# Reordering the end of the last down-projection: final two weight units run token half by token half, one split into idle normalisation storage, with the first half's final norm interleaved

A Trainium2 kernel in raw Bass, reviewed for correctness before it was run.

## The reference

~~~python
import math
import jax, jax.numpy as jnp
from jax import lax
import numpy as np
D_MODEL = 2048
BATCH = 1
SEQ = 256
DEPTH = 2
N_DIFF_HEADS = 4
DIFF_HEAD_DIM = 128
DIFF_V_DIM = 2 * DIFF_HEAD_DIM
N_DIFF_MAPS = 2 * N_DIFF_HEADS
Q_BLOCK = 128
N_RET_HEADS = 4
RET_KEY_DIM = 256
RET_V_DIM = 256
RET_CHUNK = 128
ROPE_BASE = 10000.0
NUM_BUCKETS = 32
MAX_DISTANCE = 128
POOL_WINDOWS = (2, 4, 8, 16)
N_POOL_GROUPS = 4
POOL_GROUP_DIM = D_MODEL // N_POOL_GROUPS
D_FF = 5632
CONV_WIDTH = 3
EPS = 1e-6
NEG_INF = -1e30
DIFF_QK_WIDTH = N_DIFF_HEADS * 2 * DIFF_HEAD_DIM
DIFF_V_WIDTH = N_DIFF_HEADS * DIFF_V_DIM
RET_QK_WIDTH = N_RET_HEADS * RET_KEY_DIM
RET_V_WIDTH = N_RET_HEADS * RET_V_DIM
IN_SPLITS = (DIFF_QK_WIDTH, DIFF_QK_WIDTH, DIFF_V_WIDTH,
             RET_QK_WIDTH, RET_QK_WIDTH, RET_V_WIDTH, RET_V_WIDTH)
IN_WIDTH = sum(IN_SPLITS)
MIX_WIDTH = DIFF_V_WIDTH + RET_V_WIDTH
N_PAR_LAYERS = (DEPTH + 1) // 2
N_POOL_LAYERS = DEPTH // 2
kernel_name = "hybrid_diffattn_retention_pool_convffn"
def rms_norm(x, g):
    xf = x.astype(jnp.float32)
    y = xf * lax.rsqrt(jnp.mean(xf * xf, axis=-1, keepdims=True) + EPS)
    return (y * g.astype(jnp.float32)).astype(x.dtype)
def t5_bucket(dist):
    max_exact = NUM_BUCKETS // 2
    is_small = dist < max_exact
    df = jnp.maximum(dist, 1).astype(jnp.float32)
    large = max_exact + (jnp.log(df / max_exact) / math.log(MAX_DISTANCE / max_exact)
                         * (NUM_BUCKETS - max_exact)).astype(jnp.int32)
    large = jnp.minimum(large, NUM_BUCKETS - 1)
    return jnp.where(is_small, dist, large)
def diff_attention(q, k, v, rel_bias, lam, subln, lam_init):
    B, S, _ = q.shape
    H, M, dh = N_DIFF_HEADS, N_DIFF_MAPS, DIFF_HEAD_DIM
    q = q.reshape(B, S, M, dh).transpose(0, 2, 1, 3).astype(jnp.float32) * (dh ** -0.5)
    k = k.reshape(B, S, M, dh).transpose(0, 2, 1, 3).astype(jnp.float32)
    v = v.reshape(B, S, H, DIFF_V_DIM).transpose(0, 2, 1, 3).astype(jnp.float32)
    n_blk = S // Q_BLOCK
    q_blocks = jnp.moveaxis(q.reshape(B, M, n_blk, Q_BLOCK, dh), 2, 0)
    k_pos = jnp.arange(S)
    def block(args):
        blk, qb = args
        q_pos = blk * Q_BLOCK + jnp.arange(Q_BLOCK)
        dist = q_pos[:, None] - k_pos[None, :]
        bias = rel_bias[t5_bucket(jnp.maximum(dist, 0))]
        s = jnp.einsum('bmqd,bmkd->bmqk', qb, k) + jnp.moveaxis(bias, -1, 0).astype(jnp.float32)
        s = jnp.where(dist[None, None] >= 0, s, NEG_INF)
        p = jax.nn.softmax(s, axis=-1).reshape(B, H, 2, Q_BLOCK, S)
        a = p[:, :, 0] - lam * p[:, :, 1]
        return jnp.einsum('bhqk,bhkd->bhqd', a, v)
    o = lax.map(block, (jnp.arange(n_blk), q_blocks))
    o = jnp.moveaxis(o, 0, 2).reshape(B, H, S, DIFF_V_DIM).transpose(0, 2, 1, 3)
    o = rms_norm(o, subln) * (1.0 - lam_init)
    return o.reshape(B, S, DIFF_V_WIDTH)
def rotary(t, cos, sin):
    half = t.shape[-1] // 2
    t1, t2 = t[..., :half], t[..., half:]
    return jnp.concatenate([t1 * cos - t2 * sin, t1 * sin + t2 * cos], axis=-1)
def retention(q, k, v, g):
    B, S, _ = q.shape
    H, DK, DV, C = N_RET_HEADS, RET_KEY_DIM, RET_V_DIM, RET_CHUNK
    q = q.reshape(B, S, H, DK).transpose(0, 2, 1, 3).astype(jnp.float32)
    k = k.reshape(B, S, H, DK).transpose(0, 2, 1, 3).astype(jnp.float32)
    v = v.reshape(B, S, H, DV).transpose(0, 2, 1, 3).astype(jnp.float32)
    pos = jnp.arange(S, dtype=jnp.float32)
    inv_freq = 1.0 / (ROPE_BASE ** jnp.linspace(0.0, 1.0, DK // 2, dtype=jnp.float32))
    ang = pos[:, None] * inv_freq[None, :]
    cos, sin = jnp.cos(ang), jnp.sin(ang)
    q = rotary(q, cos, sin)
    k = rotary(k, cos, sin) * (DK ** -0.5)
    log_g = jnp.log(1.0 - 2.0 ** (-5.0 - jnp.arange(H, dtype=jnp.float32)))
    idx = jnp.arange(C, dtype=jnp.float32)
    rel = idx[:, None] - idx[None, :]
    inner_decay = jnp.where(rel[None] >= 0,
                            jnp.exp(jnp.maximum(rel, 0.0)[None] * log_g[:, None, None]), 0.0)
    q_decay = jnp.exp((idx + 1.0)[None, :] * log_g[:, None])[..., None]
    k_decay = jnp.exp((C - 1.0 - idx)[None, :] * log_g[:, None])[..., None]
    chunk_decay = jnp.exp(C * log_g)[:, None, None]
    n_chunk = S // C
    def to_chunks(t):
        return jnp.moveaxis(t.reshape(B, H, n_chunk, C, t.shape[-1]), 2, 0)
    def step(state, qkv):
        qc, kc, vc = qkv
        scores = jnp.einsum('bhid,bhjd->bhij', qc, kc) * inner_decay
        out = (jnp.einsum('bhij,bhje->bhie', scores, vc)
               + jnp.einsum('bhid,bhde->bhie', qc * q_decay, state))
        state = state * chunk_decay + jnp.einsum('bhjd,bhje->bhde', kc * k_decay, vc)
        return state, out
    state0 = jnp.zeros((B, H, DK, DV), jnp.float32)
    _, o = lax.scan(step, state0, (to_chunks(q), to_chunks(k), to_chunks(v)))
    o = jnp.moveaxis(o, 0, 2).reshape(B, H, S, DV)
    o = o * lax.rsqrt(jnp.mean(o * o, axis=-1, keepdims=True) + EPS)
    o = o.transpose(0, 2, 1, 3).reshape(B, S, RET_V_WIDTH)
    return o * jax.nn.silu(g.astype(jnp.float32))
def parallel_mixer(h, w_in, w_out, rel_bias, lq1, lk1, lq2, lk2, subln, layer_idx):
    proj = jnp.einsum('bsd,de->bse', h, w_in)
    offs = np.cumsum(IN_SPLITS)[:-1].tolist()
    aq, ak, av, rq, rk, rv, rg = jnp.split(proj, offs, axis=-1)
    lam_init = 0.8 - 0.6 * math.exp(-0.3 * layer_idx)
    lam = (jnp.exp(jnp.sum(lq1.astype(jnp.float32) * lk1.astype(jnp.float32)))
           - jnp.exp(jnp.sum(lq2.astype(jnp.float32) * lk2.astype(jnp.float32))) + lam_init)
    a_out = diff_attention(aq, ak, av, rel_bias, lam, subln, lam_init)
    r_out = retention(rq, rk, rv, rg)
    mixed = jnp.concatenate([a_out, r_out], axis=-1).astype(h.dtype)
    return jnp.einsum('bse,ed->bsd', mixed, w_out)
def pool_mixer(h, w_pool, scale):
    B, S, D = h.shape
    hg = h.astype(jnp.float32).reshape(B, S, N_POOL_GROUPS, POOL_GROUP_DIM)
    cs = jnp.cumsum(hg, axis=1)
    t = jnp.arange(1, S + 1, dtype=jnp.float32)
    groups = []
    for gi, w in enumerate(POOL_WINDOWS):
        c = cs[:, :, gi]
        lagged = jnp.pad(c, ((0, 0), (w, 0), (0, 0)))[:, :S]
        count = jnp.minimum(t, float(w))[None, :, None]
        groups.append((c - lagged) / count - hg[:, :, gi])
    pooled = jnp.stack(groups, axis=2).astype(h.dtype)
    y = jnp.einsum('bsgc,gce->bsge', pooled, w_pool).reshape(B, S, D)
    return y * scale
def conv_ffn(h, w_up, conv_w, conv_b, w_down):
    u = jnp.einsum('bsd,df->bsf', h, w_up)
    S = u.shape[1]
    y = conv_b
    for tap in range(CONV_WIDTH):
        shifted = jnp.pad(u, ((0, 0), (tap, 0), (0, 0)))[:, :S]
        y = y + shifted * conv_w[CONV_WIDTH - 1 - tap]
    val, gate = jnp.split(y, 2, axis=-1)
    return jnp.einsum('bsf,fd->bsd', jax.nn.silu(gate) * val, w_down)
def setup_inputs(seed: int = 0) -> dict:
    key = jax.random.key(seed)
    ks = jax.random.split(key, 20)
    f32 = jnp.float32
    nrm = lambda k, shape, s: jax.random.normal(k, shape, f32) * s
    return {
        "x": nrm(ks[0], (BATCH, SEQ, D_MODEL), 1.0),
        "rel_bias": nrm(ks[1], (NUM_BUCKETS, N_DIFF_MAPS), 0.5),
        "mix_norm": 1.0 + nrm(ks[2], (DEPTH, D_MODEL), 0.02),
        "ffn_norm": 1.0 + nrm(ks[3], (DEPTH, D_MODEL), 0.02),
        "final_norm": 1.0 + nrm(ks[4], (D_MODEL,), 0.02),
        "w_in": nrm(ks[5], (N_PAR_LAYERS, D_MODEL, IN_WIDTH), D_MODEL ** -0.5),
        "w_out": nrm(ks[6], (N_PAR_LAYERS, MIX_WIDTH, D_MODEL), MIX_WIDTH ** -0.5),
        "lam_q1": nrm(ks[7], (N_PAR_LAYERS, DIFF_HEAD_DIM), 0.1),
        "lam_k1": nrm(ks[8], (N_PAR_LAYERS, DIFF_HEAD_DIM), 0.1),
        "lam_q2": nrm(ks[9], (N_PAR_LAYERS, DIFF_HEAD_DIM), 0.1),
        "lam_k2": nrm(ks[10], (N_PAR_LAYERS, DIFF_HEAD_DIM), 0.1),
        "diff_subln": 1.0 + nrm(ks[11], (N_PAR_LAYERS, DIFF_V_DIM), 0.02),
        "pool_w": nrm(ks[12], (N_POOL_LAYERS, N_POOL_GROUPS, POOL_GROUP_DIM, POOL_GROUP_DIM), POOL_GROUP_DIM ** -0.5),
        "pool_scale": 1.0 + nrm(ks[13], (N_POOL_LAYERS, D_MODEL), 0.02),
        "w_up": nrm(ks[14], (DEPTH, D_MODEL, 2 * D_FF), D_MODEL ** -0.5),
        "conv_w": nrm(ks[15], (DEPTH, CONV_WIDTH, 2 * D_FF), CONV_WIDTH ** -0.5),
        "conv_b": nrm(ks[16], (DEPTH, 2 * D_FF), 0.01),
        "w_down": nrm(ks[17], (DEPTH, D_FF, D_MODEL), D_FF ** -0.5),
    }
def reference(x, rel_bias, mix_norm, ffn_norm, final_norm, w_in, w_out, lam_q1, lam_k1,
              lam_q2, lam_k2, diff_subln, pool_w, pool_scale, w_up, conv_w, conv_b, w_down):
    for l in range(DEPTH):
        h = rms_norm(x, mix_norm[l])
        if l % 2 == 0:
            i = l // 2
            x = x + parallel_mixer(h, w_in[i], w_out[i], rel_bias, lam_q1[i], lam_k1[i],
                                   lam_q2[i], lam_k2[i], diff_subln[i], l).astype(x.dtype)
        else:
            j = l // 2
            x = x + pool_mixer(h, pool_w[j], pool_scale[j]).astype(x.dtype)
        h = rms_norm(x, ffn_norm[l])
        x = x + conv_ffn(h, w_up[l], conv_w[l], conv_b[l], w_down[l]).astype(x.dtype)
    return rms_norm(x, final_norm)
_drawn_inputs = setup_inputs
def setup_inputs(seed=0):
    import zlib
    import numpy as np
    out = dict(_drawn_inputs(seed))
    spreads = {}
    factors = {'ffn_norm': 3.319,
     'final_norm': 2.865,
     'lam_k1': 3.146,
     'lam_q2': 3.07,
     'diff_subln': 5.341,
     'pool_scale': 4.934,
     'conv_b': 6.905}
    for name, (base, spread) in spreads.items():
        noise = np.random.default_rng([zlib.crc32(name.encode()), seed]).standard_normal(out[name].shape)
        drawn = base * np.exp(spread * noise) if base else spread * noise
        out[name] = __import__('jax').numpy.asarray(drawn.astype(out[name].dtype))
    for name, factor in factors.items():
        out[name] = (out[name] * factor).astype(out[name].dtype)
    return out
~~~

## The kernel before

This version passed the check below.

Parts that the change does not touch are left out, as marked.

~~~python
import math
from contextlib import ExitStack
import concourse.bass as bass
from concourse import mybir
ALU = mybir.AluOpType
ACT = mybir.ActivationFunctionType
AX = mybir.AxisListType
F32 = mybir.dt.float32
F32R = mybir.dt.float32r
P = 128
EPS = 1e-6
LAM_INIT = 0.8 - 0.6 * math.exp(-0.3 * 0)
POOL_WINDOWS = (2, 4, 8, 16)
RAW_SLOTS = 4
WARM_UP = 8
KT = 4
def trunk_kernel(nc, xT, rel_bias, norm_g, w_in, w_out, lam, subln, pool_w, pool_scale,
                 w_up, conv, w_down, bucket_onehot, rot_cos, rot_sin, decay, pool_matrix, ident_in, flip_in, outT):
    D, S = xT.shape
    DT = D // P
    DEPTH = w_up.shape[0]
    FF = w_down.shape[1]
    FT = FF // P
    COLS = KT * P
    PAIRS = FF // COLS
    DN_UNITS = FF // COLS
    DN_GROUPS = D // COLS
    UP_UNITS = D // COLS
    BD = rel_bias.shape[1]
    NB = rel_bias.shape[0]
    SPAN = bucket_onehot.shape[1]
    QK_SCALE = float(P) ** -0.5
    HEAD_V = 256
    GROUPS = [(0, "s"), (1024, "q"), (2048, "t"), (512, "q"), (1536, "q"), (2560, "t"),
              (3072, "q"), (4096, "q"), (5120, "t"), (3584, "q"), (4608, "q"), (5632, "t"),
              (6144, "q"), (6656, "f")]
    NG_IN = len(GROUPS)
    HALF = COLS // 2
    ACCS = [(G, 2 * half, 4 * G + 2 * half, 2) for G, (_, kind) in enumerate(GROUPS) if kind == "f" for half in range(2)]
    ACCS += [(G, 0, 4 * G, 4) for G, (_, kind) in enumerate(GROUPS) if kind != "f"]
    ACCS.sort()
    ACC_AT = {a[2]: i for i, a in enumerate(ACCS)}
    ACC_END = {a[2] + a[3] - 1: i for i, a in enumerate(ACCS)}
    ACC_OUT = [sum(2 if GROUPS[a[0]][1] in "sq" else 1 for a in ACCS[:i + 1]) for i in range(len(ACCS))]
    QUAD_GROUPS = [G for G, (_, kind) in enumerate(GROUPS) if kind == "q"]
    U_IN = 0
    U_OUT = U_IN + NG_IN * 4
    U_UP = [U_OUT + 16, 0]
    U_DN = [U_UP[0] + 8 * PAIRS, 0]
    U_POOL = U_DN[0] + DN_UNITS * DN_GROUPS
    U_UP[1] = U_POOL + 4
    U_DN[1] = U_UP[1] + 8 * PAIRS
    G_OUT = ACC_OUT[-1]
    G_UP = [G_OUT + 4, 0]
    G_DN = [G_UP[0] + 2 * PAIRS, 0]
    G_POOL = G_DN[0] + DN_GROUPS
    G_UP[1] = G_POOL + 4
    G_DN[1] = G_UP[1] + 2 * PAIRS
    DN_USES = [(DN_UNITS - s + RAW_SLOTS - 1) // RAW_SLOTS for s in range(RAW_SLOTS)]
    R_IN = [0] * 4
    R_OUT = [NG_IN] * 4
    R_UP = [[n + 4 for n in R_OUT], None]
    R_DN = [[n + 2 * PAIRS for n in R_UP[0]], None]
    R_POOL = [n + DN_GROUPS * m for n, m in zip(R_DN[0], DN_USES)]
    R_UP[1] = [n + 1 for n in R_POOL]
    R_DN[1] = [n + 2 * PAIRS for n in R_UP[1]]
    H_BASE = [0, DT, 2 * DT, 3 * DT]
    NORM_COLS = [slice(0, S + 2), slice(0, S), slice(S, S + 2), slice(0, S), slice(0, S)]
    SQ_GROUPS = [4, 4, 3, 4, 3]
    SQ_ADDS = [5, 5, 7, 5, 4]
    SQ_BASE = [sum(SQ_ADDS[:n]) for n in range(6)]
    POOL_BANKS = [4, 6, 0, 2]
    ATTN_START = (12, 15, 24, 27)
    RET_START = (39, 42, 47, 49)
    HEAD_INVERT = ((135, 136), (138, 140), (150, 151), (153, 155), (198, 199), (201, 202), (216, 217))
    HEAD_MIX = ((137, 138, 139), (143, 144, 145), (152, 153, 154), (156, 157, 158))
    RET_NORM = (200, 203, 218)
    bounce = nc.dram_tensor("turned_rows", (P, 4 * S), F32, kind="Internal").ap()
    scratch = nc.dram_tensor("bias_strip", (BD, SPAN), F32, kind="Internal").ap()
    TURN = 32
    NEAR = [P + w for w in POOL_WINDOWS]
    ctx = ExitStack()
    with ctx:
        mixer = ExitStack()
        def sb(name, shape, dt=F32, stack=ctx):
            return stack.enter_context(nc.sbuf_tensor(name, shape, dt))
        x = sb("x", [P, DT, S])
        h = sb("h", [P, DT, 2 * S], F32R)
        raw = sb("raw", [P, RAW_SLOTS, KT, COLS])
        hi = sb("hi", [P, KT, COLS], F32R)
        lo = sb("lo", [P, KT, COLS], F32R)
        sqacc = sb("sqacc", [P, 4, S])
        sqt = sb("sqt", [P, 4, S])
# ... lines 94 to 132 left out
        CONSTS = [(relb[0:NB, :], rel_bias), (onehot[:, :], bucket_onehot), (lamv[:, :], lam),
                  (ident[:, :], ident_in), (flip[:, :], flip_in), (sub[:, :], subln)]
        TABLES = [(cos[:, :], rot_cos), (sin[:, :], rot_sin), (dec[:, :, :], decay), (pscale[:, :], pool_scale),
                  (pool_m[:, :, :], pool_matrix), (cw[:, :, :, :], conv)]
        N_CONST = len(CONSTS)
        N_TABLE = len(TABLES)
# ... lines 139 to 143 left out
        ps = ctx.enter_context(nc.psum_tensor("ps", [P, 8, 512], F32))
        def sem(name):
            return ctx.enter_context(nc.semaphore(name))
# ... lines 147 to 244 left out
        quads_f = heads[:, 4:8, :].rearrange("p q e -> p (q e)")
        turned_v = yv[:, :, :].rearrange("p q e -> p (q e)")
        quads_v = yg[:, :, :].rearrange("p q e -> p (q e)")
        turned_m = qb[0][:, :, :].rearrange("p q e -> p (q e)")
        quads_m = qb[1][:, :, :].rearrange("p q e -> p (q e)")
        x_turned_rows = yv[:, :, :].rearrange("p q e -> p (q e)")
        x_tok = x[:, 12:16, :].rearrange("p q e -> p (q e)")
        y_tok = u[:, :, :].rearrange("p (t k) s -> p t (k s)", t=2)
        LAST_BANK = 4 - 4 * ((G_DN[1] + 3) % 2)
        token = [slice(t * P, (t + 1) * P) for t in range(2)]
        RSTD_BANKS = ((5 - LAST_BANK, 3 + LAST_BANK),
                      (2 + LAST_BANK, 4 - LAST_BANK))
        rstd_b = rstd[:, 0:S]
        rstd_2 = rstd_b.unsqueeze(1).to_broadcast([P, 2, S])
        rstd_4 = rstd_b.unsqueeze(1).to_broadcast([P, 4, S])
        def acc_banks(i):
            return ps[:, 2 * (i % 2):2 * (i % 2) + 2, :]
        def by_block(view):
            return view.rearrange("p t (b s) -> p t b s", b=2)
        def mirrored(view):
            return by_block(view)[:, :, :, ::-1]
        def acc_out(i):
            G, t, _, _ = ACCS[i]
            return gate[:, 4 * (G - 12) + t:4 * (G - 12) + t + 2, :]
        def wide_bank(G):
            return 4 - 4 * (G % 2)
        def x_piece(n, kt):
# ... lines 272 to 276 left out
        def _(sp):
            def unit(view, k0, cols, u, slot, first):
                if first is not None:
                    sp.wait_ge(lo_done, first)
                sp.dma_start(raw[:, slot], view[:, k0:k0 + KT, cols]).then_inc(raw_full[slot], 16)
            def tiles(w):
                return w.rearrange("(k p) f -> p k f", p=P)
# ... lines 284 to 294 left out
            for n in range(U_OUT):
                c, kind = GROUPS[n // 4]
                move_quads(n)
                if kind == "f":
                    c += HALF * (n % 4 // 2)
                    sp.wait_ge(lo_done, KT * (n - 3))
                    sp.dma_start(raw[:, n % 4].rearrange("p k (a c) -> p (k a) c", a=2),
                                 win[:, 8 * (n % 2):8 * (n % 2) + 8, c:c + HALF]).then_inc(raw_full[n % 4], 16)
# ... lines 303 to 312 left out
                if n < 2:
                    for kt in range(KT):
                        t = 4 * n + kt
                        if t > 1:
                            sp.dma_start(x[:, t], tiles(xT)[:, t]).then_inc(x_piece(n, kt), 16)
                        sp.dma_start(raw[:, n, kt], win[:, t, c:c + COLS]).then_inc(w_piece(n, kt), 16)
                        if not t:
                            sp.dma_start(x[:, t], tiles(xT)[:, t]).then_inc(x_piece(n, kt), 16)
                    continue
                if n < 4:
                    sp.dma_start(x[:, 4 * n:4 * n + 4], tiles(xT)[:, 4 * n:4 * n + 4]).then_inc(x_in[n], 16)
                    for kt in range(KT):
                        sp.dma_start(raw[:, n, kt], win[:, 4 * n + kt, c:c + COLS]).then_inc(w_piece(n, kt), 16)
                    continue
                unit(win, 4 * (n % 4), slice(c, c + COLS), n, n % 4, KT * (n - 3) if n >= 4 else None)
# ... lines 328 to 392 left out
        def _(pe):
            def wide_unit(n, base, bank, first, last, moving, ready=None, in_rows=None):
                for kt in range(KT):
                    pe.wait_ge(lo_done, base + KT * n + kt + 1)
                    if ready is not None:
                        ready(kt)
# ... lines 399 to 406 left out
                        for row in (0, 2):
                            wide(row)
                            wide(row + 1)
                            narrow(row)
                            mm = narrow(row + 1)
                    else:
                        for m in range(4):
                            wide(m)
                            mm = narrow(m)
                    mm.then_inc(w_used, 1)
            def opening(j):
                return (0, 3) if j == 0 else ()
            def last_unit(n, acc, bank):
                pe.wait_ge(sq_added, SQ_BASE[5])
                pe.wait_ge(evacuated, G_DN[1] + 3)
                for t in range(2):
                    mm = pe.matmul(ps[:, bank, t:t + 1], sqacc[:, 0, token[t]], ones[:, 0:1], start=t == 0, stop=True,
                                   skip_group_check=True)
                mm.then_inc(base_mm, 1)
                for t in range(2):
                    for kt in range(KT):
                        if not t:
                            pe.wait_ge(lo_done, KT * n + kt + 1)
                        k = KT * (DN_UNITS - 1) + kt
                        xh, xl = act[:, k, t * P:(t + 1) * P], act[:, k, S + t * P:S + (t + 1) * P]
                        pe.matmul(acc[:, t, :], xh, hi[:, kt, :], start=False, stop=False, skip_group_check=True)
                        pe.matmul(acc[:, t, :], xh, lo[:, kt, :], start=False, stop=False, skip_group_check=True)
                        mm = pe.matmul(acc[:, t, :], xl, hi[:, kt, :], start=False, stop=kt == KT - 1, skip_group_check=True)
                    mm.then_inc(tail_mm, 1)
            def last_norm(bank, spare_banks):
                for t in range(2):
                    pe.wait_ge(token_rstd, t + 1)
                    for b in spare_banks[t]:
                        pe.matmul(ps[:, b, 0:P], rms[:, 2 + t:3 + t].to_broadcast([P, P]), ident[:, :], start=True,
                                  stop=True, skip_group_check=True).then_inc(rstd_mm, 1)
                    pe.wait_ge(scaler, t + 1)
                    for m in range(4):
                        mm = pe.matmul(ps[:, bank + t, m * P:(m + 1) * P], y_tok[:, t, m * P:(m + 1) * P], yv[:, t, 0:P],
                                       start=m == 0, stop=True, skip_group_check=True)
                    mm.then_inc(columns_mm, 1)
            def half_unit(n, acc, first, last, j):
                for kt in range(KT):
                    pe.wait_ge(lo_done, KT * n + kt + 1)
                    for a in range(2):
                        mv = h[:, 8 * j + 2 * kt + a, :]
                        for m in range(2):
                            c = slice(a * HALF + m * P, a * HALF + (m + 1) * P)
                            pe.matmul(acc[:, m, :], hi[:, kt, c], mv, start=first and kt == 0 and a == 0, stop=False,
                                      skip_group_check=True)
                        for m in range(2):
                            c = slice(a * HALF + m * P, a * HALF + (m + 1) * P)
                            mm = pe.matmul(acc[:, m, S:2 * S], lo[:, kt, c], mv[:, 0:S], start=False,
                                           stop=last and kt == KT - 1 and a == 1, skip_group_check=True)
                    mm.then_inc(w_used, 1)
            def first_unit(n, acc):
                for kt in range(KT):
                    t = KT * n + kt
                    pe.wait_ge(hi_done, t + 1)
                    pe.wait_ge(h_hi, t + 1)
                    for b in range(2):
                        pe.matmul(acc[:, b, :], h[:, t, b * P:(b + 1) * P], hi[:, kt, :], start=t == 0, stop=False,
                                  skip_group_check=True)
                    pe.wait_ge(lo_done, t + 1)
                    for b in range(2):
                        pe.matmul(acc[:, b, :], h[:, t, b * P:(b + 1) * P], lo[:, kt, :], start=False, stop=False,
                                  skip_group_check=True)
                    pe.wait_ge(h_lo, t + 1)
                    for b in range(2):
                        mm = pe.matmul(acc[:, b, :], h[:, t, S + b * P:S + (b + 1) * P], hi[:, kt, :], start=False,
                                       stop=n == 3 and kt == KT - 1, skip_group_check=True)
                    mm.then_inc(w_used, 1)
            def token_unit(n, acc, first, last, j, ready=None, src=h, base=0):
                for kt in range(KT):
                    pe.wait_ge(lo_done, base + KT * n + kt + 1)
                    if ready is not None:
                        ready(kt)
                    for t in range(2):
# ... lines 484 to 488 left out
                        mm = pe.matmul(acc[:, t, :], xl, hi[:, kt, :], start=False, stop=last and kt == KT - 1,
                                       skip_group_check=True)
                    mm.then_inc(w_used, 1)
            def sum_squares(n, bank):
                pe.wait_ge(sq_added, SQ_BASE[n + 1])
                if n != 2:
                    mm = pe.matmul(ps[:, bank, 0:S], ones[:, :], sqacc[:, 0, :], start=True, stop=True,
                                   skip_group_check=True)
                if n in (0, 2):
                    for t in range(2):
                        mm = pe.matmul(ps[:, bank, S + t:S + t + 1], sqacc[:, 0, t * P:(t + 1) * P], ones[:, 0:1],
                                       start=n == 2 and t == 0, stop=True, skip_group_check=True)
                mm.then_inc(norm_sum, 1)
            def scores(a):
                pe.wait_ge(evacuated, 5 * (a // 2) + 4)
# ... lines 504 to 510 left out
                for m in range(2):
# ... lines 512 to 514 left out
                    mm = pe.matmul(ps[:, 4 + m, S:S + P], q[:, t, 0:P], k[:, t, 0:P], start=False, stop=True,
                                   skip_group_check=True)
                mm.then_inc(score_mm, 1)
            def turn(a):
                pe.wait_ge(map2, 2 * (a + 1))
                if a:
                    pe.wait_ge(ssq_kept, a)
                for c in range(3):
                    mm = pe.matmul(ps[:, 6, c * P:(c + 1) * P], am[:, c * P:(c + 1) * P], flip[:, :], start=c == 0,
                                   stop=True, skip_group_check=True)
                mm.then_inc(turned, 1)
            def attend(a):
                pe.wait_ge(turned_sb, a + 1)
# ... lines 528 to 531 left out
                for t in range(2):
# ... lines 533 to 537 left out
                    mm = pe.matmul(o[:, P:2 * P], v[:, 1, c], amT[:, P:2 * P], start=False, stop=True,
                                   skip_group_check=True)
                mm.then_inc(head_mm, 1)
            def head_squares(n):
                pe.wait_ge(sqo_folded, n + 1)
# ... lines 543 to 548 left out
            def ret_scores(r):
# ... lines 550 to 555 left out
                for t in range(2):
# ... lines 557 to 559 left out
                    mm = pe.matmul(ps[:, 4, S:S + P], k[:, i, P:2 * P], q[:, i, P:2 * P], start=False, stop=t == 1,
                                   skip_group_check=True)
                mm.then_inc(rscore_mm, 1)
            def retain(r):
                pe.wait_ge(decayed, 2 * (r + 1))
# ... lines 565 to 567 left out
                for t in range(2):
# ... lines 569 to 571 left out
                    mm = pe.matmul(o[:, P:2 * P], v[:, 1, c], sc[:, 0, S:S + P], start=False, stop=True,
                                   skip_group_check=True)
                mm.then_inc(head_mm, 1)
            def strip_and_lambda():
                pe.wait_ge(c_in, 16 * N_CONST)
# ... lines 577 to 618 left out
            for g in range(4):
                G = G_OUT + g
# ... lines 621 to 633 left out
            for l in range(DEPTH):
                if l == 1:
                    def pool_tokens(g):
# ... lines 637 to 640 left out
                        for m in range(4):
# ... lines 642 to 645 left out
                            mm = pe.matmul(out[:, P:2 * P], z[:, 1, c], pool_m[:, g, S:S + P], start=False, stop=True,
                                           skip_group_check=True)
                        mm.then_inc(pooled_mm, 1)
                    for g in range(4):
                        if g == 0:
# ... lines 651 to 663 left out
                def up(i, first):
                    for gt in range(2):
                        G = G_UP[l] + gt
# ... lines 667 to 674 left out
                            if first and gt == 1 and j == 0:
                                sum_squares(2 * l + 1, wide_bank(G_UP[l]) + 3)
                up(0, True)
                pe.wait_ge(rms_done, 2 * l + 2)
                with pe.Fori(1, PAIRS) as i:
                    up(i, False)
                for g in range(DN_GROUPS):
                    G = G_DN[l] + g
                    pe.wait_ge(evacuated, G - 1)
                    for j in range(DN_UNITS):
                        n, whole = U_DN[l] + DN_UNITS * g + j, j == DN_UNITS - 1
                        pe.wait_ge(act_lo, l * PAIRS + j + 1)
                        if l == 1 and g == DN_GROUPS - 1 and whole:
                            last_unit(n, ps[:, wide_bank(G):wide_bank(G) + 2, :], wide_bank(G + 1))
                        elif l == 1 or g < DN_GROUPS - 1:
                            token_unit(n, ps[:, wide_bank(G):wide_bank(G) + 2, :], j == 0, whole, j, None, act)
                        else:
                            wide_unit(n, 0, wide_bank(G), j == 0, whole, lambda kt: act[:, KT * j + kt, :], None, opening(j))
            last_norm(wide_bank(G_DN[1] + 4) + 2, RSTD_BANKS)
        @block.scalar
        def _(sc_e):
            a_ = nc.scalar
            def w_hi(n, base, slot, uses, between=None):
                sc_e.wait_ge(raw_full[slot], uses)
                for kt in range(KT):
                    if n:
                        sc_e.wait_ge(w_used, base + KT * (n - 1) + kt + 1)
                    a_.activation(hi[:, kt, :], raw[:, slot, kt, :], ACT.Copy).then_inc(hi_done, 1)
                    if between is not None:
                        between(kt)
            def h_one(g, m, gain):
                t = g * 4 + m
                a_.activation(h[:, t, 0:S], x[:, t, :], ACT.Copy, scale=gains[:, gain, t:t + 1]).then_inc(h_hi, 1)
            def h_round(n, g, gain):
                for m in range(4):
                    h_one(g, m, gain)
            def h_spread(g, gain, out):
                def between(kt):
                    if kt == 1:
                        sc_e.wait_ge(evacuated, out)
# ... lines 715 to 722 left out
            def square(n, g):
# ... lines 724 to 728 left out
                a_.activation(dst[:, :, :], x[:, 4 * g:4 * g + 4, :], ACT.Square).then_inc(sq_ready, 1)
            def root(n, bank):
                sc_e.wait_ge(norm_sum, n + 1)
                w = NORM_COLS[n]
                a_.activation(rms[:, w], ps[:, bank, w], ACT.Sqrt, scale=1.0 / D, bias=eps[:, :]).then_inc(rms_done, 1)
            def exps(a):
                sc_e.wait_ge(negmaxed, a + 1)
# ... lines 736 to 740 left out
            def keep_turned(a):
                sc_e.wait_ge(turned, a + 1)
                if a:
                    sc_e.wait_ge(head_mm, a)
                a_.activation(amT[:, :], ps[:, 6, 0:384], ACT.Copy).then_inc(turned_sb, 1)
            def keep_head(n):
                sc_e.wait_ge(head_mm, n + 1)
# ... lines 748 to 750 left out
                a_.activation(heads[:, 2 * i:2 * i + 2, :], ps[:, 7, :].rearrange("p (t s) -> p t s", t=2),
                              ACT.Copy).then_inc(head_kept, 1)
                if n:
                    sc_e.wait_ge(ssq_mm, n)
# ... lines 755 to 760 left out
            def first_half_in(i):
                _, _, n, units = ACCS[i]
                sc_e.wait_ge(w_used, KT * (n + units))
                a_.activation(acc_out(i), acc_banks(i)[:, :, 0:S], ACT.Copy).then_inc(half_in, 1)
            def ret_gate(g):
                sc_e.wait_ge(evacuated, G_OUT - 1 + g)
                a_.activation(gate[:, 4 * g:4 * g + 4, :], gate[:, 4 * g:4 * g + 4, :], ACT.Silu).then_inc(gated_r, 1)
            def mixed_hi(n):
                sc_e.wait_ge(mix_f32, 2 * (n + 1))
                a_.activation(mixed[:, 2 * n:2 * n + 2, 0:S], mt[:, :, :], ACT.Copy).then_inc(mix_hi, 1)
            sc_e.dma_start(gains[:, :, :], norm_g).then_inc(g_in, 16)
            sc_e.dma_start(x[:, 1], xT.rearrange("(k p) s -> p k s", p=P)[:, 1]).then_inc(x_piece(0, 1), 16)
            sc_e.wait_ge(setup, 2)
            a_.activation(spare[:, :], eps[:, :], ACT.Copy)
            for n in range(2):
                for kt in range(KT):
# ... lines 777 to 780 left out
                    if n:
                        sc_e.wait_ge(w_used, kt + 1)
                    a_.activation(hi[:, kt, :], raw[:, n, kt, :], ACT.Copy).then_inc(hi_done, 1)
                    if not n and not kt:
                        sc_e.wait_ge(g_in, 16)
                        sc_e.wait_ge(x_piece(n, kt), 16)
                        h_one(n, kt, 0)
            for n in range(2, 4):
                sc_e.wait_ge(x_in[n], 16)
                for kt in range(KT):
                    h_one(n, kt, 0)
                    sc_e.wait_ge(w_piece(n, kt), 16)
                    sc_e.wait_ge(w_used, KT * (n - 1) + kt + 1)
                    a_.activation(hi[:, kt, :], raw[:, n, kt, :], ACT.Copy).then_inc(hi_done, 1)
            def beside_hi(n):
                def between(kt):
# ... lines 797 to 816 left out
            for n in range(4, U_OUT):
# ... lines 818 to 824 left out
                if n == 7:
                    root(0, 7)
                    sc_e.wait_ge(strip_mm, 1)
                    a_.activation(strip, ps[0:BD, 4, 0:SPAN], ACT.Copy).then_inc(strip_sb, 1)
                    sc_e.wait_ge(strip_sb, 1)
                    sc_e.dma_start(scratch, strip).then_inc(strip_out, 16)
# ... lines 831 to 891 left out
            def act_hi_pair(p, i):
                sc_e.wait_ge(gated, p + 1)
                a_.activation(act[:, bass.ds(i * 4, 4), 0:S], yg[:, :, :], ACT.Copy).then_inc(act_hi, 1)
            sc_e.wait_ge(table_in, 16 * N_TABLE)
            for l in range(DEPTH):
                if l == 1:
                    def project_out(g, ts=range(2)):
                        sc_e.wait_ge(w_used, KT * (U_POOL + g + 1))
                        if g == 3:
                            sc_e.wait_ge(pooled_mm, 1)
# ... lines 902 to 904 left out
                    def last_squares(kt):
                        if kt == 1:
                            sc_e.wait_ge(evacuated, G_DN[0] + 4)
                            square(2, 3)
                        if kt == 3:
# ... lines 910 to 995 left out
                def weigh(kt, g):
                    t = 4 * g - 4 + kt
                    sc_e.wait_ge(sq_ready, 4 * 4 + g)
                    a_.activation(x[:, t, :], x[:, t, :], ACT.Copy, scale=gains[:, 4, t:t + 1]).then_inc(weighted, 1)
                for g in range(1, DN_GROUPS):
                    for j in range(DN_UNITS):
                        s = j % 4
                        between = None
                        if j == 6 and l == 0:
                            between = lambda kt: h_one(g - 1, kt, 2)
                        if j == 7 and l == 0 and g == 3:
                            a_.activation(spare[:, :], eps[:, :], ACT.Sqrt)
                        if j == 6 and l == 1:
                            between = lambda kt: weigh(kt, g)
                        w_hi(U_DN[l] + j, g * (DN_UNITS * KT), s, (g * DN_USES[s] + (R_DN[l][s] + j // 4 + 1)) * 16,
                             between)
                        if j == 5:
                            sc_e.wait_ge(evacuated, g + G_DN[l])
                            square(2 * l + 2, g - 1)
            a_.activation(spare[:, :], eps[:, :], ACT.Sqrt)
            def token_root(t):
                sc_e.wait_ge(rows_added, t + 1)
                a_.activation(sqt[:, 2 * t:2 * t + 2, :].rearrange("p k s -> p (k s)"), y_tok[:, t, :], ACT.Square,
                              accum_out=rms[:, 6 + t:7 + t]).then_inc(rows_squared, 1)
                sc_e.wait_ge(rows_squared, t + 1)
                sc_e.wait_ge(base_ready, 1)
                a_.activation(rms[:, t:t + 1], rms[:, 6 + t:7 + t], ACT.Sqrt, scale=1.0 / D,
                              bias=rms[:, 4 + t:5 + t]).then_inc(token_rms, 1)
            def copy_rstd(t):
                sc_e.wait_ge(rstd_mm, 2 * t + 2)
                bank = RSTD_BANKS[t][1]
                a_.activation(rstd[:, token[t]], ps[:, bank, 0:P], ACT.Copy).then_inc(rstd_copied, 1)
            def weigh_columns(t):
                sc_e.wait_ge(columns_mm, t + 1)
                for m in range(4):
                    a_.activation(yg[:, m, token[t]], ps[:, wide_bank(G_DN[1] + 4) + 2 + t, m * P:(m + 1) * P], ACT.Copy,
                                  scale=gains[:, 4, 12 + m:13 + m]).then_inc(columns_out, 1)
            token_root(0)
            copy_rstd(0)
            token_root(1)
            weigh_columns(0)
            copy_rstd(1)
            weigh_columns(1)
            sc_e.wait_ge(columns_out, 8)
            sc_e.dma_start(outT.rearrange("(k p) s -> p k s", p=P)[:, 12:16, token[1]], yg[:, :, token[1]]
                           ).then_inc(out_done, 16)
        @block.vector
        def _(ve):
            def w_lo(n, base, slot, kts=range(KT), between=None):
                for kt in kts:
                    ve.wait_ge(hi_done, base + KT * n + kt + 1)
                    ve.tensor_tensor(lo[:, kt, :], raw[:, slot, kt, :], hi[:, kt, :].bitcast(F32),
                                     ALU.subtract).then_inc(lo_done, 1)
                    if between is not None:
                        between(kt)
            def add_squares(n, g):
                ve.wait_ge(sq_ready, 4 * n + g + 1)
                if g > 1:
                    ve.wait_ge(sq_added, SQ_BASE[n] + g - 1)
                ve.tensor_tensor(sqacc[:, :, :], sqacc[:, :, :], sqt[:, :, :], ALU.add).then_inc(sq_added, 1)
            def fold_squares(n):
                ve.wait_ge(sq_added, SQ_BASE[n] + SQ_GROUPS[n] - 1)
                ve.tensor_tensor(sqacc[:, 0:2, :], sqacc[:, 0:2, :], sqacc[:, 2:4, :], ALU.add).then_inc(sq_added, 1)
                ve.wait_ge(sq_added, SQ_BASE[n] + SQ_GROUPS[n])
# ... lines 1060 to 1087 left out
            def take_out(i):
# ... lines 1089 to 1091 left out
                if kind == "t":
                    ve.wait_ge(w_used, KT * (n + units))
                    for t in range(2):
                        last = ve.tensor_scalar(vb[G // 3 % 2][:, t, :], acc[:, t, :], rstd[:, S + t:S + t + 1], None, ALU.mult)
# ... lines 1096 to 1100 left out
                halves = sum(GROUPS[a[0]][1] == "f" for a in ACCS[:i + 1])
                ve.wait_ge(half_in, halves)
                ve.tensor_tensor(dst, dst, acc[:, :, S:2 * S], ALU.add).then_inc(half_sum, 1)
                ve.wait_ge(half_sum, halves)
                ve.tensor_tensor(dst, dst, rstd_2, ALU.mult).then_inc(evacuated, 1)
            def turn_first_rows():
                ve.wait_ge(w_used, KT * 4)
                rows = acc_banks(0).rearrange("p t (m q f) -> p q (t m) f", m=4, q=4)
                ve.transpose(turned_f.rearrange("p (q k s) -> p q k s", q=4, k=8), rows).then_inc(first_turned, 1)
            def turn_rows(G):
                ve.wait_ge(w_used, KT * (4 * G + 4))
                rows = acc_banks(ACC_AT[4 * G]).rearrange("p t (m q f) -> p q (t m) f", m=4, q=4)
                ve.transpose(turned_u.rearrange("p (q k s) -> p q k s", q=4, k=8), rows).then_inc(rows_turned, 1)
# ... lines 1114 to 1381 left out
            def gate_values(p):
                ve.wait_ge(silu_done, p + 1)
                ve.tensor_tensor(yg[:, :, :], yv[:, :, :], yg[:, :, :], ALU.mult).then_inc(gated, 1)
            def act_lo_pair(p, i):
                ve.wait_ge(act_hi, p + 1)
                ve.wait_ge(gated, p + 1)
                ve.tensor_tensor(act[:, bass.ds(i * 4, 4), S:2 * S], yg[:, :, :],
                                 act[:, bass.ds(i * 4, 4), 0:S].bitcast(F32), ALU.subtract).then_inc(act_lo, 1)
            def turn_down(l, g, step):
                ve.wait_ge(w_used, KT * (U_DN[l] + DN_UNITS * (g + 1)))
                b, tok, feat = wide_bank(G_DN[l] + g), step // 4 * TURN, step % 4 * TURN
                rows = ps[tok:tok + TURN, b:b + 2, :].rearrange("p t (m f) -> p t m f", m=4)[:, :, :, feat:feat + TURN]
# ... lines 1394 to 1399 left out
            def add_down(l, g):
                ve.wait_ge(w_used, KT * (U_DN[l] + DN_UNITS * (g + 1)))
                b, xs = wide_bank(G_DN[l] + g), x[:, 4 * g:4 * g + 4, :]
                ve.tensor_tensor(xs, ps[:, b:b + 4, 0:S], xs, ALU.add).then_inc(x_half, 1)
                ve.wait_ge(x_half, 2 + l + 1)
                ve.tensor_tensor(xs, ps[:, b:b + 4, S:2 * S], xs, ALU.add).then_inc(evacuated, 1)
            for l in range(DEPTH):
# ... lines 1407 to 1495 left out
                        tap0(q, PAIRS - 1, l, 1)
                    if j == 6:
                        gate_values((l + 1) * PAIRS - 1)
                    if j == 7:
                        act_lo_pair((l + 1) * PAIRS - 1, PAIRS - 1)
                for g in range(1, DN_GROUPS):
                    for j in range(DN_UNITS):
                        between = None
                        if 1 <= j <= 4:
                            between = lambda kt: turn_down(l, g - 1, 4 * (j - 1) + kt)
                        if j == 7 and l == 0:
                            between = lambda kt: h_lo_group(2, g - 1, 2, [kt])
                        w_lo(U_DN[l] + DN_UNITS * g + j, 0, j % 4, between=between)
                        if j == 4:
                            add_turned(l, g - 1)
                        if j == 8 and g > 1:
                            add_squares(2 * l + 2, g - 1)
                        if j == 9 and g == 3:
                            fold_squares(2 * l + 2)
                        if l == 1 and g == 1 and j == 0:
                            ve.transpose(x_turned_rows.rearrange("p (b k c) -> p b k c", b=4, k=8),
                                         x[:, 12:16, :].rearrange("p m (t b s) -> p b (m t) s", t=2, b=4)).then_inc(x_rows, 1)
            def add_rows(t):
                ve.wait_ge(tail_mm, t + 1)
                rows = ps[:, wide_bank(G_DN[1] + 3) + t, :].rearrange("p (m q c) -> p q m c", m=4, q=4)
# ... lines 1521 to 1523 left out
            def token_inverse(t):
                ve.wait_ge(token_rms, t + 1)
                ve.reciprocal(rms[:, 2 + t:3 + t], rms[:, t:t + 1]).then_inc(token_rstd, 1)
                ve.wait_ge(token_rstd, t + 1)
                ve.tensor_scalar(yv[:, t, 0:P], ident[:, :], rms[:, 2 + t:3 + t], None, ALU.mult).then_inc(scaler, 1)
            def scale_columns(t, g):
                ve.wait_ge(rstd_mm, 2 * t + 1)
                ve.wait_ge(weighted, 12)
                bank = RSTD_BANKS[t][0]
                xs = x[:, 4 * g:4 * g + 4, token[t]]
                ve.tensor_tensor(xs, ps[:, bank, 0:P].unsqueeze(1).to_broadcast([P, 4, P]), xs, ALU.mult).then_inc(out_ready, 1)
            ve.wait_ge(base_mm, 1)
            ve.tensor_scalar(rms[:, 4:6], ps[:, wide_bank(G_DN[1] + 4), 0:2], 1.0 / D, EPS, ALU.mult, ALU.add
                             ).then_inc(base_ready, 1)
            for b in range(4):
                ve.wait_ge(x_there[b], 64)
            add_rows(0)
            token_inverse(0)
            add_rows(1)
            scale_columns(0, 0)
            scale_columns(0, 1)
            token_inverse(1)
            scale_columns(1, 0)
            scale_columns(1, 1)
        @block.gpsimd
        def _(pool_e):
            g_ = nc.gpsimd
            rot_n = [0]
            def rotate(buf, i):
                t1, t2 = buf[:, 2 * i, :], buf[:, 2 * i + 1, :]
                def mark(ins):
                    ins.then_inc(rotA, 1)
                    rot_n[0] += 1
                if rot_n[0]:
# ... lines 1558 to 1574 left out
            for t in range(2):
                pool_e.wait_ge(rstd_copied, t + 1)
                g_.tensor_tensor(x[:, 8:12, token[t]], x[:, 8:12, token[t]],
                                 rstd[:, token[t]].unsqueeze(1).to_broadcast([P, 4, P]), ALU.mult).then_inc(out_pool, 1)
def _constants(S):
    import numpy as np
# ... lines 1581 to 1605 left out
def kernel(**inputs):
# ... lines 1607 to 1611 left out
    S = a["x"].shape[1]
# ... lines 1613 to 1640 left out
    for name, v in arrays.items():
        v = np.ascontiguousarray(v)
        feed[f"in_{name}"] = v
        args.append(nc.dram_tensor(f"in_{name}", v.shape, mybir.dt.from_np(v.dtype), kind="ExternalInput").ap())
    out = nc.dram_tensor("out_T", (a["x"].shape[2], S), F32, kind="ExternalOutput").ap()
# ... lines 1646 to 1649 left out
~~~

## The change

The last down-projection group of layer 1 should finish token half 0 earlier, so that its row add, RMS and final scaling overlap the matmuls of token half 1. To do so, the last two weight units are held on chip together. The first is split into high and low parts in `h[:, 0:8, :]`, which the down-projection no longer needs, and the second uses the usual `hi` and `lo`. The tensor engine runs both units for half 0, then both for half 1, and issues half 0's norm matmuls part way through half 1. The scalar and vector tails are reordered to complete half 0 before starting half 1.

~~~diff
--- before.py
+++ after.py
@@ -77,8 +77,10 @@
     RET_NORM = (200, 203, 218)
     bounce = nc.dram_tensor("turned_rows", (P, 4 * S), F32, kind="Internal").ap()
     scratch = nc.dram_tensor("bias_strip", (BD, SPAN), F32, kind="Internal").ap()
     TURN = 32
+    TAIL = 2
+    NORM_AT = (0, 3)
     NEAR = [P + w for w in POOL_WINDOWS]
     ctx = ExitStack()
     with ctx:
         mixer = ExitStack()
@@ -253,8 +255,12 @@
         LAST_BANK = 4 - 4 * ((G_DN[1] + 3) % 2)
         token = [slice(t * P, (t + 1) * P) for t in range(2)]
         RSTD_BANKS = ((5 - LAST_BANK, 3 + LAST_BANK),
                       (2 + LAST_BANK, 4 - LAST_BANK))
+        def tail_weights(i):
+            if i == TAIL - 1:
+                return hi, lo
+            return h[:, 8 * i:8 * i + KT, :], h[:, 8 * i + KT:8 * i + 2 * KT, :]
         rstd_b = rstd[:, 0:S]
         rstd_2 = rstd_b.unsqueeze(1).to_broadcast([P, 2, S])
         rstd_4 = rstd_b.unsqueeze(1).to_broadcast([P, 4, S])
         def acc_banks(i):
@@ -415,36 +421,44 @@
                             mm = narrow(m)
                     mm.then_inc(w_used, 1)
             def opening(j):
                 return (0, 3) if j == 0 else ()
-            def last_unit(n, acc, bank):
+            def base_sums(bank):
                 pe.wait_ge(sq_added, SQ_BASE[5])
                 pe.wait_ge(evacuated, G_DN[1] + 3)
                 for t in range(2):
                     mm = pe.matmul(ps[:, bank, t:t + 1], sqacc[:, 0, token[t]], ones[:, 0:1], start=t == 0, stop=True,
                                    skip_group_check=True)
                 mm.then_inc(base_mm, 1)
+            def tail_units(n, acc, bank):
                 for t in range(2):
-                    for kt in range(KT):
-                        if not t:
-                            pe.wait_ge(lo_done, KT * n + kt + 1)
-                        k = KT * (DN_UNITS - 1) + kt
-                        xh, xl = act[:, k, t * P:(t + 1) * P], act[:, k, S + t * P:S + (t + 1) * P]
-                        pe.matmul(acc[:, t, :], xh, hi[:, kt, :], start=False, stop=False, skip_group_check=True)
-                        pe.matmul(acc[:, t, :], xh, lo[:, kt, :], start=False, stop=False, skip_group_check=True)
-                        mm = pe.matmul(acc[:, t, :], xl, hi[:, kt, :], start=False, stop=kt == KT - 1, skip_group_check=True)
+                    for i in range(TAIL):
+                        w_high, w_low = tail_weights(i)
+                        if not t and i == TAIL - 1:
+                            base_sums(bank)
+                        for kt in range(KT):
+                            if not t:
+                                pe.wait_ge(lo_done, KT * (n + i) + kt + 1)
+                            k = KT * (DN_UNITS - TAIL + i) + kt
+                            xh, xl = act[:, k, t * P:(t + 1) * P], act[:, k, S + t * P:S + (t + 1) * P]
+                            pe.matmul(acc[:, t, :], xh, w_high[:, kt, :], start=False, stop=False, skip_group_check=True)
+                            pe.matmul(acc[:, t, :], xh, w_low[:, kt, :], start=False, stop=False, skip_group_check=True)
+                            mm = pe.matmul(acc[:, t, :], xl, w_high[:, kt, :], start=False,
+                                           stop=i == TAIL - 1 and kt == KT - 1, skip_group_check=True)
+                            if t and (i, kt) == NORM_AT:
+                                last_norm(0, bank + 2, RSTD_BANKS)
                     mm.then_inc(tail_mm, 1)
-            def last_norm(bank, spare_banks):
-                for t in range(2):
-                    pe.wait_ge(token_rstd, t + 1)
-                    for b in spare_banks[t]:
-                        pe.matmul(ps[:, b, 0:P], rms[:, 2 + t:3 + t].to_broadcast([P, P]), ident[:, :], start=True,
-                                  stop=True, skip_group_check=True).then_inc(rstd_mm, 1)
-                    pe.wait_ge(scaler, t + 1)
-                    for m in range(4):
-                        mm = pe.matmul(ps[:, bank + t, m * P:(m + 1) * P], y_tok[:, t, m * P:(m + 1) * P], yv[:, t, 0:P],
-                                       start=m == 0, stop=True, skip_group_check=True)
-                    mm.then_inc(columns_mm, 1)
+                last_norm(1, bank + 2, RSTD_BANKS)
+            def last_norm(t, bank, spare_banks):
+                pe.wait_ge(token_rstd, t + 1)
+                for b in spare_banks[t]:
+                    pe.matmul(ps[:, b, 0:P], rms[:, 2 + t:3 + t].to_broadcast([P, P]), ident[:, :], start=True,
+                              stop=True, skip_group_check=True).then_inc(rstd_mm, 1)
+                pe.wait_ge(scaler, t + 1)
+                for m in range(4):
+                    mm = pe.matmul(ps[:, bank + t, m * P:(m + 1) * P], y_tok[:, t, m * P:(m + 1) * P], yv[:, t, 0:P],
+                                   start=m == 0, stop=True, skip_group_check=True)
+                mm.then_inc(columns_mm, 1)
             def half_unit(n, acc, first, last, j):
                 for kt in range(KT):
                     pe.wait_ge(lo_done, KT * n + kt + 1)
                     for a in range(2):
@@ -683,24 +697,25 @@
                     pe.wait_ge(evacuated, G - 1)
                     for j in range(DN_UNITS):
                         n, whole = U_DN[l] + DN_UNITS * g + j, j == DN_UNITS - 1
                         pe.wait_ge(act_lo, l * PAIRS + j + 1)
-                        if l == 1 and g == DN_GROUPS - 1 and whole:
-                            last_unit(n, ps[:, wide_bank(G):wide_bank(G) + 2, :], wide_bank(G + 1))
-                        elif l == 1 or g < DN_GROUPS - 1:
+                        if l == 1 and g == DN_GROUPS - 1 and j == DN_UNITS - TAIL:
+                            pe.wait_ge(act_lo, (l + 1) * PAIRS)
+                            tail_units(n, ps[:, wide_bank(G):wide_bank(G) + 2, :], wide_bank(G + 1))
+                            break
+                        if l == 1 or g < DN_GROUPS - 1:
                             token_unit(n, ps[:, wide_bank(G):wide_bank(G) + 2, :], j == 0, whole, j, None, act)
                         else:
                             wide_unit(n, 0, wide_bank(G), j == 0, whole, lambda kt: act[:, KT * j + kt, :], None, opening(j))
-            last_norm(wide_bank(G_DN[1] + 4) + 2, RSTD_BANKS)
         @block.scalar
         def _(sc_e):
             a_ = nc.scalar
-            def w_hi(n, base, slot, uses, between=None):
+            def w_hi(n, base, slot, uses, between=None, out=hi, behind=1):
                 sc_e.wait_ge(raw_full[slot], uses)
                 for kt in range(KT):
                     if n:
-                        sc_e.wait_ge(w_used, base + KT * (n - 1) + kt + 1)
-                    a_.activation(hi[:, kt, :], raw[:, slot, kt, :], ACT.Copy).then_inc(hi_done, 1)
+                        sc_e.wait_ge(w_used, base + KT * (n - behind) + (kt + 1 if out is hi else 0))
+                    a_.activation(out[:, kt, :], raw[:, slot, kt, :], ACT.Copy).then_inc(hi_done, 1)
                     if between is not None:
                         between(kt)
             def h_one(g, m, gain):
                 t = g * 4 + m
@@ -1006,8 +1021,13 @@
                         if j == 7 and l == 0 and g == 3:
                             a_.activation(spare[:, :], eps[:, :], ACT.Sqrt)
                         if j == 6 and l == 1:
                             between = lambda kt: weigh(kt, g)
+                        i = j - (DN_UNITS - TAIL)
+                        if l == 1 and g == DN_GROUPS - 1 and i >= 0:
+                            w_hi(U_DN[l] + j, g * (DN_UNITS * KT), s, (g * DN_USES[s] + (R_DN[l][s] + j // 4 + 1)) * 16,
+                                 between, tail_weights(i)[0], TAIL)
+                            continue
                         w_hi(U_DN[l] + j, g * (DN_UNITS * KT), s, (g * DN_USES[s] + (R_DN[l][s] + j // 4 + 1)) * 16,
                              between)
                         if j == 5:
                             sc_e.wait_ge(evacuated, g + G_DN[l])
@@ -1031,21 +1051,21 @@
                     a_.activation(yg[:, m, token[t]], ps[:, wide_bank(G_DN[1] + 4) + 2 + t, m * P:(m + 1) * P], ACT.Copy,
                                   scale=gains[:, 4, 12 + m:13 + m]).then_inc(columns_out, 1)
             token_root(0)
             copy_rstd(0)
+            weigh_columns(0)
             token_root(1)
-            weigh_columns(0)
             copy_rstd(1)
             weigh_columns(1)
             sc_e.wait_ge(columns_out, 8)
             sc_e.dma_start(outT.rearrange("(k p) s -> p k s", p=P)[:, 12:16, token[1]], yg[:, :, token[1]]
                            ).then_inc(out_done, 16)
         @block.vector
         def _(ve):
-            def w_lo(n, base, slot, kts=range(KT), between=None):
+            def w_lo(n, base, slot, kts=range(KT), between=None, halves=(hi, lo)):
                 for kt in kts:
                     ve.wait_ge(hi_done, base + KT * n + kt + 1)
-                    ve.tensor_tensor(lo[:, kt, :], raw[:, slot, kt, :], hi[:, kt, :].bitcast(F32),
+                    ve.tensor_tensor(halves[1][:, kt, :], raw[:, slot, kt, :], halves[0][:, kt, :].bitcast(F32),
                                      ALU.subtract).then_inc(lo_done, 1)
                     if between is not None:
                         between(kt)
             def add_squares(n, g):
@@ -1504,9 +1524,11 @@
                         if 1 <= j <= 4:
                             between = lambda kt: turn_down(l, g - 1, 4 * (j - 1) + kt)
                         if j == 7 and l == 0:
                             between = lambda kt: h_lo_group(2, g - 1, 2, [kt])
-                        w_lo(U_DN[l] + DN_UNITS * g + j, 0, j % 4, between=between)
+                        tail = l == 1 and g == DN_GROUPS - 1 and j >= DN_UNITS - TAIL
+                        w_lo(U_DN[l] + DN_UNITS * g + j, 0, j % 4, between=between,
+                             halves=tail_weights(j - (DN_UNITS - TAIL)) if tail else (hi, lo))
                         if j == 4:
                             add_turned(l, g - 1)
                         if j == 8 and g > 1:
                             add_squares(2 * l + 2, g - 1)
@@ -1538,11 +1560,11 @@
             for b in range(4):
                 ve.wait_ge(x_there[b], 64)
             add_rows(0)
             token_inverse(0)
-            add_rows(1)
             scale_columns(0, 0)
             scale_columns(0, 1)
+            add_rows(1)
             token_inverse(1)
             scale_columns(1, 0)
             scale_columns(1, 1)
         @block.gpsimd
~~~

## The check

The check is the build for the chip, then a run in the instruction-level simulator with its race detector on. The run must end, and the outputs must be finite and agree with the reference within bounds. The ways it can end:

A. it passes
B. a data race: two accesses to the same memory (SBUF, PSUM or DRAM) that nothing orders, a PSUM bank conflict among them
C. a semaphore race: a wait that different increments can meet, or an increment or clear that is not ordered with a wait and can change what the wait sees
D. deadlock or hang: instructions wait on each other for ever, whether the build finds the cycle, the simulator stops, or the run times out
E. NaN or inf turns up in an output or on the way
F. wrong values: finite, but they differ from the reference by more than the check allows
G. a read of memory that was never written or still holds another tile's data, or an access out of bounds
H. the build refuses the kernel: no space, an operand or instruction that the hardware rules do not allow, or a check of the builder such as low-precision accumulation
I. the chip stops the program with an error

## The review, before the run

Numbers used: KT=4, DN_UNITS=11, PAIRS=11, DN_GROUPS=4, TAIL=2. The tail is j=9 and j=10 of l=1, g=3. Nk is the absolute index of unit j=k.

**Reuse of `h` (highest risk).** Unit 9 writes its high part to `h[:, 0:4, :]` and its low part to `h[:, 4:8, :]`.
- Shape and dtype match: `h` is F32R with rows of 2S=512=COLS.
- The last known PE readers are the layer-1 up units. The scalar engine waits `w_used >= base + KT*(n-2) + 0` = 4·N7, so every unit through j=6 has finished, well past the up units.
- PE consumed `h` after vector's `h_lo` writes, so those are ordered too.
- Vector writes the low half only after unit 9's `hi_done`, which inherits that wait.
- `h_one(g - 1, kt, 2)` and `h_lo_group(2, ...)` inside the down loop run only for `l == 0`.
- Even if the elided `turn_down` used `h` as scratch, it ends at j=4. Vector's `lo_done` for j=6 follows it, and PE's unit 6 needs that.

**Reuse of `hi` and `lo` by unit 10.** Unit 9 no longer touches them, so unit 8 is the previous user.
- `tail_weights(1)[0]` is the same object `hi`, so `out is hi` holds. The wait is 4·N8+kt+1, at most 4·N8+4.
- Unit 8 goes through `token_unit`, which increments `w_used` once per kt after both token halves. That reaches exactly 4·N8+4.
- Unit 9 does not increment `w_used`, and the only visible wait that counted it was the one changed to `behind`. `turn_down` for l=1 stops at group 2.
- `lo` follows through `hi_done`. Unit 8's vector read of `hi` follows through `lo_done`, PE and `w_used`.

**Raw slots and counts.** `w_lo` and `w_hi` still increment `lo_done` and `hi_done` four times per unit in the same order. SP slot reuse and the `raw_full` counts do not move. PE waits `KT * (n + i) + kt + 1`, correct for both units. `act_lo >= 22` covers j=10 after the `break`.

**Forward progress.**
- `base_sums` needs `SQ_BASE[5]` = 26. `fold_squares(4)` comes after vector's j=9 split, and that split does not need PE's unit 9.
- At t=1, (0,3), PE waits `token_rstd >= 1`. That needs `tail_mm` 1 and `base_mm`, both already issued, then `add_rows(0)`, `token_root(0)` and `token_inverse(0)`.
- Scalar reaches `token_root(0)` after unit 10's split, which needs only unit 8.
- Vector's `scale_columns(0, ·)` needs `rstd_mm >= 1` and `weighted` 12, and comes before `add_rows(1)`. Scalar's `copy_rstd(0)` and `weigh_columns(0)` need `rstd_mm` 2 and `columns_mm` 1. PE issues all these before `tail_mm` 2, so moving both blocks earlier makes no cycle.
- `last_norm(1)` then finds `token_rstd` 2.

**PSUM.** Let L=LAST_BANK and O=4−L.
- Accumulators are L and L+1; base sums are O.
- Half 0 uses O+1 and L+3 for rstd and O+2 for columns. Half 1 uses L+2 and O for rstd and O+3 for columns.
- `last_norm(0)` starts groups while L+1 is still open, but none of its `start=True` matmuls touches L+1, so its written-bits survive.
- Vector reads L, then O+1, and scalar reads L+3, then O+2, while PE writes L+1: no shared bank. O is overwritten only after `token_rstd` 2, long after vector's base read. O and O+1 are free from group 2 by `evacuated >= G_DN[1] + 3`.

**Tail SBUF buffers.** `y_tok[:, t]`, `yv[:, t, 0:P]`, the `rms` columns, `yg[:, m, token[t]]` and `sqt[:, 2t:2t+2]` are separate per half. `scale_columns` touches x rows 0–7, and `add_rows(1)` presumably reads x rows 12–15.

**Python details.** `mm.then_inc(tail_mm, 1)` attaches to i=1, kt=3, because `last_norm` has its own `mm`. `continue` skips only the j==5 work. `between` is None for j≥9.

**Numerics.** Each half adds the same products in the same order.

**Least trusted place:** the loan of `h[:, 0:8, :]`, since elided lines could hold another view of it. Nothing visible uses it this late.

Chances: A 0.91, B 0.04, C 0.01, D 0.015, E 0.002, F 0.01, G 0.003, H 0.008, I 0.002.

Forecast: A.

## The result

The version passed the check. It also gave the right result on a Trainium2 chip.

## Why

The run passed, so what follows is which lines carry the weight. With the given sizes KT is 4, DN_UNITS 11, DN_GROUPS 4 and TAIL 2. The changed units are j=9 and j=10 of layer 1, g=3. Nk below is the absolute number of unit j=k.

**Two weight units live at once.** `tail_units` walks both units for token half 0 and then both again for half 1, so unit 9 must survive until half 1. `tail_weights` gives it `h[:, 0:4, :]` and `h[:, 4:8, :]` and leaves `hi, lo` to unit 10. No later visible line writes any of the four.

**The loan of `h`.** Before writing unit 9, the scalar engine waits for `w_used` to reach 4·(N9−2)+0 = 4·N7. Every unit through j=6 is then finished, and so are the layer's up units, by all that is shown the last readers of `h`, though their operands stand in lines left out. The vector engine's low part follows through `hi_done`. The other visible users of `h` in the down loop are guarded by `l == 0`.

**`hi` and `lo` under unit 10.** Unit 8 used them last. The wait is 4·N8+kt+1, and unit 8 still goes through `token_unit`, which raises `w_used` once per kt, to 4·N9 in all. `lo` is protected through `hi_done`.
- `tail_units` never raises `w_used`. With `behind=1`, unit 10 would wait for 4·N9+1, which nothing supplies. In code order the scalar's wait for unit 10 precedes its tail, while PE needs unit 10's `lo_done` to finish half 0, so both would stop (not run).
- `out is hi` tests identity. A slice of `hi` passed instead would drop the `kt + 1` term, and the scalar could overwrite `hi[:, 1]` while unit 8 still reads it (not run).

**Written-bits in PSUM.** G_DN[1] is 80, so LAST_BANK is 0. The accumulators are banks 0 and 1, and the base sums use bank 4. `last_norm(0, ...)` now runs while bank 1 is open, and its `start=True` matmuls go to banks 5, 3 and 6. By the Trainium skill's page on PSUM, such a matmul clears the written-bits of its whole bank in the quadrants it touches. Had one of them been in bank 1, half 1's partial sum would have been lost (not run).

**Bank sharing between engines.** While PE fills bank 1, the vector engine reads bank 0 and then 5, and the scalar engine reads 3 and then 6. `scale_columns` waits for `2 * t + 1` and `copy_rstd` for `2 * t + 2`, which match the two `rstd_mm` increments per half. Bank 4 is rewritten only in half 1's norm, after `token_rstd` 2, which follows the vector's read of the base sums. `pe.wait_ge(evacuated, G_DN[1] + 3)` covers the older contents.

**Forward progress.** PE stops at `(i, kt) == NORM_AT` only when `t` is 1. `tail_mm` 1 and `base_mm` come earlier in PE's order, and `add_rows(0)`, `token_root(0)` and `token_inverse(0)` need nothing later from PE. From PE, the moved `scale_columns(0, ·)` and `weigh_columns(0)` need only `rstd_mm` and `columns_mm`, which PE raises before `tail_mm` 2; the wait for `weighted` 12 is met by the scalar's `weigh` calls at j=6 of g=1 to 3. Without the `t and` test, PE would wait in half 0 for a `token_rstd` that needs `tail_mm` 1, later in its own order (not run).

**Not settled.** Other views of `h` could stand in lines left out; the clean race detector speaks against a conflict. No run leaves out one of these guards, and no timing is shown.

## On a chip

The chip run gave the right result, but one right result does not try every relative timing of PE in bank 1 against the vector and scalar reads of its neighbours. The Trainium skill's page on PSUM says that engines meeting in one bank and quadrant raise an error and spoil data; that they keep to different banks here rests on the code's bank numbers.

## The review in hindsight

The forecast was right. The deciding step was the count for unit 10: "at most 4·N8+4", reached because unit 8 "goes through `token_unit`", together with the remark that unit 9 raises no `w_used`. The other was the bank table with "none of its `start=True` matmuls touches L+1", which is what makes an early norm harmless to the open sum.

One small gap: it argued that O and O+1 are free but not L+2, L+3, O+2 and O+3, which the norm also overwrites. The same lines close it. Group 83 begins with `pe.wait_ge(evacuated, G - 1)`, and `base_sums` waits for 83, so the counted evacuations of all earlier groups, the up groups among them, come first. The doubt about `h` was placed fairly, since only lines left out could hold another user.

## What to carry to other kernels

When a loop's last trips are split off and stop raising a progress semaphore, recount every wait on it: the last value it reaches must still satisfy each waiter. When an idle buffer is borrowed, find its last reader and the count that proves that reader finished. When new `start=True` matmuls are placed inside an open accumulation, list banks by number, because on trn2 such a matmul clears the written-bits of its whole bank in the quadrants it writes.
